# A change to a kernel

A Trainium2 kernel in raw Bass. Each change is traced through the code before it is run; then its result is given, and at the end why.

## The inputs

From the reference program:

~~~python
D_MODEL = 1024
BATCH = 1
SEQ = 2048
DEPTH = 1
N_MIXERS = 4
EPS = 1e-6
Q_BLOCK = 128
CHUNK = 64
ML_HEADS = 8
ML_DV = D_MODEL // ML_HEADS
ML_DQK = D_MODEL // (2 * ML_HEADS)
SB_HEADS = 16
SB_DH = D_MODEL // SB_HEADS
FX_HEADS = 16
FX_DH = D_MODEL // FX_HEADS
GLA_HEADS = 4
GLA_DK = D_MODEL // (2 * GLA_HEADS)
GLA_DV = D_MODEL // GLA_HEADS
GLA_RANK = 16
GLA_TAU = 16.0
D_FF = ((8 * D_MODEL + 3 * 256 - 1) // (3 * 256)) * 256
ML_IN = 2 * ML_HEADS * ML_DQK + 2 * ML_HEADS * ML_DV + 2 * ML_HEADS
SB_IN = 3 * SB_HEADS * SB_DH
FX_IN = 4 * FX_HEADS * FX_DH + FX_HEADS
GLA_IN = 2 * GLA_HEADS * GLA_DK + 2 * GLA_HEADS * GLA_DV + GLA_RANK
kernel_name = 'hybrid_mlstm_stickbreak_fox_gla_trunk'
_drawn_inputs = setup_inputs
def setup_inputs(seed: int = 0) -> dict:
    key = jax.random.key(seed)
    keys = jax.random.split(key, 26)
    f32 = jnp.float32
    def nrm(i, shape, scale):
        return jax.random.normal(keys[i], shape, f32) * scale
    n_ml = len(range(0, DEPTH, N_MIXERS))
    n_sb = len(range(1, DEPTH, N_MIXERS))
    n_fx = len(range(2, DEPTH, N_MIXERS))
    n_gla = len(range(3, DEPTH, N_MIXERS))
    d = D_MODEL
    ml_b_if = jnp.concatenate([
        jnp.broadcast_to(nrm(10, (n_ml, ML_HEADS), 0.1), (n_ml, ML_HEADS)),
        jnp.linspace(3.0, 6.0, ML_HEADS, dtype=f32)[None, :] + nrm(11, (n_ml, ML_HEADS), 0.1)], axis=-1)
    return {
        'x': nrm(0, (BATCH, SEQ, d), 1.0),
        'mix_norm_g': 1.0 + nrm(1, (DEPTH, d), 0.05),
        'ffn_norm_g': 1.0 + nrm(2, (DEPTH, d), 0.05),
        'ffn_w_gate': nrm(3, (DEPTH, d, D_FF), d ** -0.5),
        'ffn_w_up': nrm(4, (DEPTH, d, D_FF), d ** -0.5),
        'ffn_w_down': nrm(5, (DEPTH, D_FF, d), D_FF ** -0.5),
        'ml_w_in': nrm(6, (n_ml, d, ML_IN), d ** -0.5),
        'ml_b_if': ml_b_if,
        'ml_norm_g': 1.0 + nrm(7, (n_ml, ML_HEADS * ML_DV), 0.05),
        'ml_w_out': nrm(8, (n_ml, ML_HEADS * ML_DV, d), (ML_HEADS * ML_DV) ** -0.5),
        'sb_w_in': nrm(9, (n_sb, d, SB_IN), d ** -0.5),
        'sb_w_out': nrm(12, (n_sb, SB_HEADS * SB_DH, d), (SB_HEADS * SB_DH) ** -0.5),
        'fx_w_in': nrm(13, (n_fx, d, FX_IN), d ** -0.5),
        'fx_b_f': jnp.linspace(2.0, 5.0, FX_HEADS, dtype=f32)[None, :] + nrm(14, (n_fx, FX_HEADS), 0.1),
        'fx_q_norm_g': 1.0 + nrm(15, (n_fx, FX_DH), 0.05),
        'fx_k_norm_g': 1.0 + nrm(16, (n_fx, FX_DH), 0.05),
        'fx_w_out': nrm(17, (n_fx, FX_HEADS * FX_DH, d), (FX_HEADS * FX_DH) ** -0.5),
        'gla_w_in': nrm(18, (n_gla, d, GLA_IN), d ** -0.5),
        'gla_w_gate_up': nrm(19, (n_gla, GLA_RANK, GLA_HEADS * GLA_DK), GLA_RANK ** -0.5),
        'gla_b_gate': nrm(20, (n_gla, GLA_HEADS * GLA_DK), 0.1),
        'gla_norm_g': 1.0 + nrm(21, (n_gla, GLA_HEADS * GLA_DV), 0.05),
        'gla_w_out': nrm(22, (n_gla, GLA_HEADS * GLA_DV, d), (GLA_HEADS * GLA_DV) ** -0.5),
    }
def setup_inputs(seed=0):
    import zlib
    import numpy as np
    out = dict(_drawn_inputs(seed))
    spreads = {}
    factors = {}
    for name, (base, spread) in spreads.items():
        noise = np.random.default_rng([zlib.crc32(name.encode()), seed]).standard_normal(out[name].shape)
        drawn = base * np.exp(spread * noise) if base else spread * noise
        out[name] = jnp.asarray(drawn.astype(out[name].dtype))
    for name, factor in factors.items():
        out[name] = (out[name] * factor).astype(out[name].dtype)
    return out
~~~

## The kernel

This version passes the check below. Parts that the changes do not touch are left out, as marked.

~~~python
from contextlib import ExitStack
import concourse.bass as bass
from concourse import mybir
F32 = mybir.dt.float32
F32R = mybir.dt.float32r
BF16 = mybir.dt.bfloat16
ALU = mybir.AluOpType
ACT = mybir.ActivationFunctionType
AX_X = mybir.AxisListType.X
P = 128
D = 1024
SEQ = 2048
HEADS = 8
DV = D // HEADS
DQK = D // (2 * HEADS)
FF = 2816
EPS = 1e-6
KD = D // P
# ... lines 19 to 21 left out
NB = 512
TBS = TOK // NB
VW = DV + 1
# ... lines 25 to 62 left out
def mlstm_layer(nc, x, mix_norm_g, ffn_norm_g, w_gate, w_up, w_down, w_in, b_if, norm_g, w_out, out):
# ... lines 64 to 70 left out
    with ExitStack() as ctx:
        def sem(name):
            return ctx.enter_context(nc.semaphore(name))
# ... lines 74 to 86 left out
        KB = 1024
        r_u = region(64 * KB)
        u_hi = place("u_hi", r_u, [P, TBS, KD, NB], F32R)
        u_lo = place("u_lo", r_u + 32 * KB, [P, TBS, KD, NB], F32R)
        r_v = region(TILES * HEADS * VW * 4)
        v1 = place("v1", r_v, [P, TILES, HEADS, VW], F32)
# ... lines 93 to 95 left out
        hg = place("hg", r_q, [P, KD, TOK], F32)
        wo1 = [place("wo1_hi", r_q, [P, KD, NB], F32R), place("wo1_lo", r_q + 16 * KB, [P, KD, NB], F32R)]
        gain1 = place("gain1", r_q + 12 * KB, [P, D], F32)
        r_a = region(16 * KB)
        wp_hi = [place(f"wp_hi{s}", r_a + 8 * KB * s, [P, KD, P], F32R) for s in range(2)]
        wp_lo = [place(f"wp_lo{s}", r_a + 8 * KB * s + 4 * KB, [P, KD, P], F32R) for s in range(2)]
# ... lines 102 to 106 left out
        raw = [place(f"raw{s}", r_b + 8 * KB * s, [P, KD, 2 * P], F32) for s in range(2)]
        r_c = region(28 * KB + HEADS * VW * 4)
# ... lines 109 to 116 left out
        if_w = place("if_w", r_c + 12 * KB, [P, KD, P], F32R)
        raw_first = place("raw_first", r_c + 24 * KB, [P, KD, 2 * P], F32)
        v_st = place("v_st", r_c, [P, 2, NB], F32)
        dmat = place("dmat", r_c + 12 * KB, [P, HEADS, P], F32)
        hrow = place("hrow", r_c + 16 * KB, [P, HEADS, DV], F32)
        qkc = place("qkc", r_c + 20 * KB, [P, QK_BLOCKS, P], F32)
        kw = place("kw", r_c + 24 * KB, [P, HEADS, DQK], F32)
        qw = place("qw", r_c + 26 * KB, [P, 4, P], F32)
        num = place("num", r_c + 28 * KB, [P, HEADS, VW], F32)
        wo0 = [place("wo0_hi", r_c, [P, KD, NB], F32R), place("wo0_lo", r_c + 16 * KB, [P, KD, NB], F32R)]
        wo = [wo0, wo1]
        wo_raw = [place("wo0_raw", r_c + 16 * KB, [P, KD, NB], F32), place("wo1_raw", r_q + 16 * KB, [P, KD, NB], F32)]
        t23_op = place("t23_op", r_c, [P, 2, 2, 4, NB], F32R)
        t4_op = place("t4_op", r_v, [P, 4, 2, 4, P], F32R)
        raw_f = [[place(f"raw_f{f}{s}", (r_b if f == 0 else r_q + 24 * KB) + 4 * KB * s, [P, KD, P], F32)
# ... lines 132 to 145 left out
        state = small("state", [P, 4, VW])
# ... lines 147 to 152 left out
        if_raw = small("if_raw", [P, KD, 2 * HEADS])
# ... lines 154 to 167 left out
        ps = ctx.enter_context(nc.psum_tensor("ps", [P, 8, NB], F32))
        ops_hbm = nc.dram_tensor("ops_hbm", [HALVES, 7, GROUPS, P, NB], F32, kind="Internal").ap()
        h_hbm = nc.dram_tensor("h_hbm", [SEQ // P, P, D], F32, kind="Internal").ap()
        def banks(b, n=1):
            return ps[:, b:b + n, :].rearrange("p b n -> p (b n)")
# ... lines 173 to 182 left out
        h_stored = [sem(f"h_stored{i}") for i in range(TILES)]
        res_loaded = [sem(f"res_loaded{s}") for s in range(4)]
        bias_loaded = sem("bias_loaded")
        out_stored = sem("out_stored")
        last_stored = sem("last_stored")
        const_pool = sem("const_pool")
        const_dve = sem("const_dve")
        prep_done = sem("prep_done")
        pool_passed = sem("pool_passed")
        dve_passed = sem("dve_passed")
        sp_passed = sem("sp_passed")
        ssq_done = sem("ssq_done")
        var_done = sem("var_done")
        lnv_done = sem("lnv_done")
        rstd0_done = sem("rstd0_done")
        rstd_step = sem("rstd_step")
        xn_done = sem("xn_done")
        xt_done = sem("xt_done")
        uhi_done = sem("uhi_done")
        ulo_done = sem("ulo_done")
        split_hi = sem("split_hi")
        split_lo = sem("split_lo")
        if_hi_done = sem("if_hi_done")
        if_lo_done = sem("if_lo_done")
        if_done = sem("if_done")
        proj_done = sem("proj_done")
        qk_kept = sem("qk_kept")
        v_staged = sem("v_staged")
        vt_done = sem("vt_done")
        v_kept = sem("v_kept")
        gate_dve = sem("gate_dve")
        gate_act = sem("gate_act")
        colt_turned = sem("colt_turned")
        colt_kept = sem("colt_kept")
        qkc_ready = sem("qkc_ready")
        wint_spread = sem("wint_spread")
        darg_done = sem("darg_done")
        k_turned = sem("k_turned")
        dmat_done = sem("dmat_done")
        dec_done = sem("dec_done")
        qw_done = sem("qw_done")
# ... lines 224 to 230 stand in the diff
        sq_done = sem("sq_done")
        post_step = sem("post_step")
        hln_done = sem("hln_done")
        hrs_done = sem("hrs_done")
        h_done = sem("h_done")
        h_turned = sem("h_turned")
        ht_kept = sem("ht_kept")
        o_step = sem("o_step")
        o_gated = sem("o_gated")
        hg0_done = sem("hg0_done")
        hg1_done = sem("hg1_done")
        wohi_done = sem("wohi_done")
        wolo_done = sem("wolo_done")
        hghi_done = sem("hghi_done")
        hglo_done = sem("hglo_done")
        outp_done = sem("outp_done")
        res_added = sem("res_added")
        t_made = sem("t_made")
        t_made_pool = sem("t_made_pool")
        turned2 = sem("turned2")
        op_hi_done = sem("op_hi_done")
        op_lo_done = sem("op_lo_done")
        w_summed = sem("w_summed")
        w_hi_done = sem("w_hi_done")
        w_lo_done = sem("w_lo_done")
        fed = sem("fed")
        kept_act = sem("kept_act")
        kept_dve = sem("kept_dve")
        t_summed = sem("t_summed")
        e_hi_done = sem("e_hi_done")
        ea_lo_done = sem("ea_lo_done")
        e_lo_done = sem("e_lo_done")
        drained = sem("drained")
        added = sem("added")
        quad_done = sem("quad_done")
        def past(count):
            return count + 1
        def start_at_one(engine, *counters):
            for counter in counters:
                engine.sem_inc(counter, 1)
        def tile_of(i):
            return i // 4, slice((i % 4) * P, (i % 4) * P + P)
        def four(ap):
            return ap.rearrange("p (k n) -> p k n", k=4)
        def feed_source(q, s):
            f0, f1 = raw_f[0][s], raw_f[1][s]
            lower, upper = slice(0, 4), slice(4, 8)
# ... lines 278 to 291 left out
        def unit_read(n):
            b = unit_bank(n)
            if n < 4:
                return banks(b, 2).rearrange("p (k t) -> p k t", k=KD)
            part = (n - 4) % 3
            if part == 0:
                return banks(b, 2).rearrange("p (k t) -> p k t", k=KD)
# ... lines 299 to 301 left out
        def unit_home(n, lo):
# ... lines 303 to 306 left out
            now = slice(p * P, p * P + P)
# ... lines 308 to 321 left out
        def head_values(c):
            return v1[:, c, :, 0:DV]
        @block.sync
        def _(sp):
            def load_out(jj):
                for s in range(2):
                    rows = slice(4 * s, 4 * s + 4)
# ... lines 329 to 336 left out
            for h in range(HALVES):
# ... lines 338 to 390 left out
                def load_down(i):
                    kind, a, b, _ = DOWN_LOADS[i]
                    cols_ = slice(NB, 2 * NB) if kind[2] == "2" else slice(0, NB)
# ... lines 394 to 437 left out
        def _(pool):
# ... lines 439 to 452 left out
            nc.gpsimd.memset(state[:, :, :], 0.0).then_inc(const_pool, 1)
# ... lines 454 to 463 left out
            def set_ones():
                nc.gpsimd.memset(v1[:, :, :, DV:VW], 1.0).then_inc(prep_done, 1)
# ... lines 466 to 472 left out
            for h in range(HALVES):
                def squares(c):
                    pool.wait_ge(num_kept, h * 16 + c * 2 + 2)
                    pool.wait_ge(h_turned, past(h * 8 + c))
                    nc.gpsimd.tensor_tensor(hrow[:, :, :], num[:, :, 0:DV], num[:, :, 0:DV], ALU.mult)\
# ... lines 478 to 517 left out
                def store_out(first, half, after, rows=2):
                    cols_ = slice(half * NB, half * NB + NB)
# ... lines 520 to 537 left out
        def _(act):
# ... lines 539 to 546 left out
            def norm_hi(i, cols_, bank):
                act.wait_ge(xt_done, past(i + 1))
                t, now = cols_
                nc.scalar.copy(u_hi[:, t, :, now], banks(bank, 2).rearrange("p (k t) -> p k t", k=KD))\
                    .then_inc(uhi_done, 1)
            def split_block(h, b):
# ... lines 553 to 556 left out
                nc.scalar.copy(wp_hi[b % 2][:, :, :], src[:, :, at:at + P]).then_inc(split_hi, 1)
# ... lines 558 to 565 left out
            def split_beside(h, c, s):
                act.wait_ge(proj_done, past(h * PJ + c * 2 + (groups_until(VB) + 1 - s)))
                act.wait_ge(raw_loaded[s], h * (16 * RAW) + c * 16 + 16 * (RAW_VB + 2 - s))
                nc.scalar.copy(wp_hi[s][:, :, :], raw[s][:, :, 0:P]).then_inc(split_hi, 1)
            def split_out(h, jj, s):
                act.wait_ge(wo_loaded[s], h * 32 + 16 * (jj + 1))
                rows = slice(4 * s, 4 * s + 4)
                nc.scalar.copy(wo[jj][0][:, rows, :], wo_raw[jj][:, rows, :]).then_inc(wohi_done, 1)
            start_at_one(act, qk_kept, v_staged, ht_kept, o_gated)
            act.wait_ge(const_pool, EPS_SET)
            for h in range(HALVES):
# ... lines 577 to 592 left out
                nc.scalar.copy(if_w[:, :, :].rearrange("p k (a c) -> p k a c", c=32)[:, :, 0:2, 0:HEADS],
                               if_raw[:, :, :].rearrange("p k (a c) -> p k a c", a=2)).then_inc(if_hi_done, 1)
                def gate_part(b):
# ... lines 596 to 600 left out
                    if b == 3:
# ... lines 602 to 604 left out
                        nc.scalar.copy(negm[0:HEADS, :], t4[:, :]).then_inc(gate_act, 1)
# ... lines 606 to 609 left out
                        nc.scalar.copy(wint[0:HEADS, :], t2[:, :]).then_inc(gate_act, 1)
                def keep_qk(b, t, n):
                    act.wait_ge(proj_done, past(h * PJ + n + 1))
                    nc.scalar.mul(qk[:, b, t * NB:t * NB + NB], banks(2 * (b % 2) + t),
                                  1.0 if b < 4 else float(DQK) ** -0.5).then_inc(qk_kept, 1)
                act.wait_ge(const_dve, 1)
                keep_qk(0, 0, 0)
                keep_qk(1, 0, 1)
                keep_qk(0, 1, 2)
                split_block(h, 2)
                gate_part(1)
                keep_qk(1, 1, 3)
                for b in range(2, QK_BLOCKS):
                    split_block(h, b + 1)
                    gate_part(b)
                    for t in range(TBS):
                        keep_qk(b, t, 2 * b + t)
                def stage_v(i, s):
                    act.wait_ge(proj_done, past(h * PJ + i + (groups_until(VA) + 1)))
                    if s is None:
                        act.wait_ge(vt_done, past(h * 16 + max(0, i - 1)))
                        s = i % 2
                    else:
                        act.wait_ge(vt_done, past(h * 16 + i - 1))
                    nc.scalar.copy(v_st[:, s, :], banks(s)).then_inc(v_staged, 1)
                def copy_qk(c):
                    nc.scalar.copy(qkc[:, :, :], qk[:, :, bass.ds(c * P, P)]).then_inc(qkc_ready, 1)
                act.wait_ge(colt_turned, h + 1)
                act.wait_ge(gate_dve, h * 13 + 13)
                act.wait_ge(gate_act, h * 7 + 7)
                act.wait_ge(qk_kept, past(h * 16 + 16))
                split_block(h, VA + 1)
                for b in range(VA, VB - 1):
                    stage_v(b - VA, None)
                    split_block(h, b + 2)
                copy_qk(h * 0)
                def decay_matrix(c):
                    act.wait_ge(darg_done, h * 8 + c + 1)
                    for i in range(HEADS):
                        nc.scalar.activation(dmat[:, i, :], ps[:, 4 + i // 4, (i % 4) * P:(i % 4) * P + P], ACT.Exp,
                                             bias=colt[:, c, i:i + 1]).then_inc(dmat_done, 1)
                def head_rstd(c):
                    act.wait_ge(post_step, h * 88 + c * 11 + 7)
# ... lines 653 to 663 stand in the diff
                        .then_inc(ht_kept, 1)
                def sigmoid(j, bank, dst):
                    act.wait_ge(proj_done, past(h * PJ + j + (groups_until(OA) + 1)))
                    nc.scalar.activation(banks(bank), banks(bank), ACT.Exp, scale=-1.0).then_inc(o_step, 1)
                    act.wait_ge(o_step, h * 32 + j * 2 + 1)
                    nc.scalar.activation(banks(bank), banks(bank), ACT.Ln, bias=1.0).then_inc(o_step, 1)
                    act.wait_ge(o_step, h * 32 + j * 2 + 2)
                    nc.scalar.activation(dst, banks(bank), ACT.Exp, scale=-1.0).then_inc(o_gated, 1)
                def sigmoid_kept(j, bank):
                    sigmoid(j, bank, qk[:, bass.ds(j, 1), 0:NB].rearrange("p a n -> p (a n)"))
                def chunk(c, is_first, v_before, v_beside, is_last=False):
                    if v_before:
                        stage_v(c * 2 + (V_BLOCKS - 1), 1)
                    decay_matrix(c)
# ... lines 678 to 687 stand in the diff
                        copy_qk(c + 1)
                    if v_beside:
                        stage_v(c * 2 + V_BLOCKS, 0)
                    else:
                        sigmoid_kept(c * 2 - 8, 0)
                    split_beside(h, c, 0)
                    head_rstd(c)
                act.wait_ge(colt_kept, h + 1)
                chunk(0, True, True, True)
                with act.Fori(1, TILES // 2) as c:
                    chunk(c, False, True, True)
                chunk(TILES // 2, False, True, False)
                with act.Fori(TILES // 2 + 1, TILES - 1) as c:
                    chunk(c, False, False, False)
                chunk(TILES - 1, False, False, False, True)
                sigmoid_kept(O_BLOCKS - 1, 1)
                keep_turned(TILES - 1)
                def split_gated(i):
                    t, now = tile_of(i)
                    nc.scalar.copy(u_hi[:, t, :, now], hg[:, :, i * P:i * P + P]).then_inc(hghi_done, 1)
                for u in range(OB, UNITS):
                    i = u - OB
                    if u + 1 < UNITS:
                        split_block(h, u + 1)
                    if i in (1, 2, 3, 4):
                        act.wait_ge(hg0_done, h * 8 + 8)
                        act.wait_ge(proj_done, past(h * PJ + groups_until(OB)))
                        split_gated(i - 1)
                    if i in (5, 6):
                        split_out(h, 0, i - 5)
                    sigmoid(O_BLOCKS + i, i % 2, banks(i % 2))
                act.wait_ge(hg1_done, past(h * 8 + 8))
                for i in range(TILES // 2, TILES):
                    split_gated(i)
                split_out(h, 1, 0)
                split_out(h, 1, 1)
                def feed_hi(n, q):
                    s, slot = q % 2, q % RING
                    if q < 4:
                        act.wait_ge(raw_f_loaded[0][s], h * (16 * GROUPS) + n * 16 + 16)
                    elif q >= 12:
# ... lines 729 to 734 left out
                    nc.scalar.copy(four(ring[slot][:, 0, :]), feed_source(q, s)).then_inc(w_hi_done, 1)
# ... lines 736 to 740 left out
                def op_hi(n):
                    act.wait_ge(turned2, h * OP_UNITS + n + 1)
                    nc.scalar.copy(unit_home(n, 0), unit_read(n)).then_inc(op_hi_done, 1)
                def first_kept(s):
                    act.wait_ge(fed, h * NF + s + 1)
                    act.wait_ge(h_stored[4], h * 16 + 16)
                    nc.scalar.copy(kept[0][s][:, :], banks(2 + s)).then_inc(kept_act, 1)
# ... lines 748 to 767 left out
                def drain_hi(e):
# ... lines 769 to 774 left out
                    nc.scalar.copy(ring[e % 3][:, 0, :], g_in[e % 4][:, :]).then_inc(e_hi_done, 1)
# ... lines 776 to 784 left out
                    nc.scalar.copy(ring[3 + e % 3][:, 0, :], drain_source(e)[:, :]).then_inc(e_hi_done, 1)
                def feed_kept(n, q, b, is_second):
# ... lines 787 to 797 left out
                    if q == 0:
                        if b == 0:
                            act.wait_ge(ops_stored[0], h * 672 + n * 56)
                        elif not is_second:
                            act.wait_ge(ops_stored[1], h * 560 + n * 56 - 56)
                    if q in (0, 1):
                        nc.scalar.copy(kept[b][q][:, :], banks(x0 + q)).then_inc(kept_act, 1)
# ... lines 805 to 807 left out
                    if q in (4, 5):
                        nc.scalar.copy(kept[b][q - 2][:, :], banks(x0 + q - 4)).then_inc(kept_act, 1)
                    if q in (6, 7):
                        v0 = 0 if b == 0 else 6
                        nc.scalar.copy(kept[b][q - 2][:, :], banks(v0 + q - 6)).then_inc(kept_act, 1)
# ... lines 813 to 820 left out
                def feed_group(n, b, is_second=False):
                    last = isinstance(n, int) and n == GROUPS - 1
                    for q in range(14):
# ... lines 824 to 826 left out
                        elif not last:
                            feed_hi(n + 1, q - RING)
                        elif q >= 10 and q < 13:
# ... lines 830 to 843 left out
        def _(dve):
# ... lines 845 to 861 left out
            def norm_lo(i, cols_, bank):
                dve.wait_ge(uhi_done, i + 1)
                t, now = cols_
                nc.vector.tensor_tensor(u_lo[:, t, :, now], banks(bank, 2).rearrange("p (k t) -> p k t", k=KD),
# ... lines 866 to 884 left out
            def split_out(h, jj, s):
                dve.wait_ge(wohi_done, h * 4 + 2 * jj + s + 1)
                rows = slice(4 * s, 4 * s + 4)
                nc.vector.tensor_tensor(wo[jj][1][:, rows, :], wo_raw[jj][:, rows, :],
                                        wo[jj][0][:, rows, :].bitcast(F32), ALU.subtract).then_inc(wolo_done, 1)
            start_at_one(dve, split_lo, if_lo_done, h_done, ulo_done, v_kept, state_done, sd_done, hg1_done,
# ... lines 891 to 894 left out
            for h in range(HALVES):
# ... lines 896 to 915 left out
                def gate_part(b):
# ... lines 917 to 964 left out
                        nc.vector.tensor_tensor(wint[32:32 + HEADS, :], t2[:, :], wint[0:HEADS, :].bitcast(F32),
                                                ALU.subtract).then_inc(gate_dve, 1)
                    if b == 7:
                        dve.wait_ge(colt_turned, h + 1)
                        nc.vector.tensor_copy(colt[:, :, :],
                                              ps[:, 6:8, :].rearrange("p b (c n) -> p (b c) n", n=P)[:, :, 0:72])\
                            .then_inc(colt_kept, 1)
                for b in range(QK_BLOCKS):
                    if b > 0:
                        split_block(h, b + 1)
                    gate_part(b)
                dve.wait_ge(prep_done, h * 5 + 5)
                def keep_v(i, head, s, t):
                    dve.wait_ge(vt_done, past(h * 16 + i + 1))
                    where = v1[:, 4 * t:4 * t + 4, :, 0:DV]
                    if isinstance(head, int):
                        where = where[:, :, head, :]
                    else:
                        where = where[:, :, bass.ds(head, 1), :].rearrange("p c a n -> p (c a) n")
                    nc.vector.tensor_copy(where, banks(s).rearrange("p (c n) -> p c n", n=P)).then_inc(v_kept, 1)
                split_block(h, VA + 1)
                for b in range(VA, VB - 1):
                    split_block(h, b + 2)
                    keep_v(b - VA, b - VA, b % 2, 0)
                def weigh(c):
                    dve.wait_ge(wint_spread, h * 8 + c + 1)
                    nc.vector.tensor_copy(dec[:, :], banks(2).rearrange("p (g t) -> p g t", t=P)[:, :, P - 1])\
                        .then_inc(dec_done, 1)
                    dve.wait_ge(qkc_ready, h * 8 + c + 1)
                    nc.vector.tensor_tensor(qw[:, :, :], banks(2).rearrange("p (g t) -> p g t", t=P), qkc[:, 0:4, :],
                                            ALU.mult).then_inc(qw_done, 1)
                    dve.wait_ge(k_turned, h * 8 + c + 1)
                    nc.vector.tensor_tensor(kw[:, :, :], banks(3).rearrange("p (i n) -> p i n", n=DQK),
                                            colt[:, c, 32:32 + HEADS].unsqueeze(2).broadcast_to([P, HEADS, DQK]),
                                            ALU.mult).then_inc(kw_done, 1)
                def weigh_scores(c, q):
                    dve.wait_ge(s_done, h * 8 + c + 1)
                    dve.wait_ge(dmat_done, h * 64 + c * 8 + 4 * q + 4)
                    heads = dmat[:, 4 * q:4 * q + 4, :].rearrange("p (g a) t -> p g a t", a=2)
                    nc.vector.tensor_tensor(heads, ps[:, 6:8, 2 * q * P:2 * q * P + 2 * P]
# ... lines 1005 to 1015 stand in the diff
                    dve.wait_ge(num_kept, h * 16 + c * 2 + 2)
                    nc.vector.scalar_tensor_tensor(out=hv[:, 0, :], in0=num[:, :, DV], scalar=-1.0,
                                                   in1=colt[:, c, 64:64 + HEADS], op0=ALU.mult, op1=ALU.max)\
                        .then_inc(post_step, 1)
                    dve.wait_ge(post_step, p0 + 1)
                    nc.vector.tensor_tensor(hv[:, 0, :], hv[:, 0, :], num[:, :, DV], ALU.max).then_inc(post_step, 1)
                    dve.wait_ge(post_step, p0 + 2)
                    nc.vector.reciprocal(hv[:, 1, :], hv[:, 0, :]).then_inc(post_step, 1)
                    dve.wait_ge(sq_done, h * 8 + c + 1)
                    nc.vector.tensor_reduce(hv[:, 2, :], hrow[:, :, :], AX_X, ALU.add).then_inc(post_step, 1)
                    dve.wait_ge(post_step, p0 + 4)
                    nc.vector.tensor_tensor(hv[:, 3, :], hv[:, 1, :], hv[:, 1, :], ALU.mult).then_inc(post_step, 1)
                    dve.wait_ge(post_step, p0 + 5)
                    nc.vector.tensor_tensor(hv[:, 4, :], hv[:, 3, :], hv[:, 2, :], ALU.mult).then_inc(post_step, 1)
                    dve.wait_ge(post_step, p0 + 6)
                    nc.vector.tensor_scalar(hv[:, 5, :], hv[:, 4, :], 1.0 / DV, EPS, ALU.mult, ALU.add)\
                        .then_inc(post_step, 1)
                def head_scale_b(c):
                    p0 = h * 88 + c * 11
                    dve.wait_ge(hrs_done, h * 8 + c + 1)
                    nc.vector.tensor_tensor(hv[:, 8, :], hv[:, 7, :], hv[:, 7, :], ALU.mult).then_inc(post_step, 1)
                    dve.wait_ge(post_step, p0 + 8)
                    nc.vector.scalar_tensor_tensor(out=hv[:, 9, :], in0=hv[:, 8, :], scalar=-0.5, in1=hv[:, 5, :],
                                                   op0=ALU.mult, op1=ALU.mult).then_inc(post_step, 1)
                    dve.wait_ge(post_step, p0 + 9)
                    nc.vector.scalar_tensor_tensor(out=hv[:, 8, :], in0=hv[:, 9, :], scalar=1.5, in1=hv[:, 7, :],
                                                   op0=ALU.add, op1=ALU.mult).then_inc(post_step, 1)
                    dve.wait_ge(post_step, p0 + 10)
                    nc.vector.tensor_tensor(hv[:, 0, :], hv[:, 8, :], hv[:, 1, :], ALU.mult).then_inc(post_step, 1)
                    dve.wait_ge(post_step, p0 + 11)
                    nc.vector.tensor_tensor(hrow[:, :, :], num[:, :, 0:DV],
                                            hv[:, 0, :].unsqueeze(2).broadcast_to([P, HEADS, DV]), ALU.mult)\
                        .then_inc(h_done, 1)
                def chunk(c, v_before, v_beside):
                    weigh(c)
                    if v_before:
                        if isinstance(c, int):
                            keep_v(2 * c + 7, (2 * c + 7) % V_BLOCKS, 1, 0 if c == 0 else 1)
                        else:
                            keep_v(c * 2 + 7, c * 2 - 1, 1, 1)
# ... lines 1056 to 1063 left out
                    if v_beside:
# ... lines 1065 to 1071 left out
                def gate_heads(i, t, sig):
                    return nc.vector.scalar_tensor_tensor(
                        out=hg[:, i, t * NB:t * NB + NB].rearrange("p (c n) -> p c n", n=P),
                        in0=v1[:, 4 * t:4 * t + 4, i, 0:DV], scalar=head_g[:, i:i + 1],
# ... lines 1076 to 1109 left out
                def feed_sums(n, q):
                    s = q % 2
                    f0, f1 = raw_f[0][s], raw_f[1][s]
                    lower, upper = slice(0, 4), slice(4, 8)
# ... lines 1114 to 1243 left out
                def add_product(i):
# ... lines 1245 to 1247 left out
                    for j in range(4) if i == 6 else (0, 2):
# ... lines 1249 to 1256 left out
                        nc.vector.tensor_tensor(rows, ps[:, bank + j:bank + j + n, :], rows, ALU.add).then_inc(added, 1)
# ... lines 1258 to 1297 left out
                def feed_group(n, b, is_second=False):
                    last = isinstance(n, int) and n == GROUPS - 1
                    for q in range(14):
# ... lines 1301 to 1303 left out
                        elif not last:
                            feed_lo(n + 1, q - RING)
                        elif q >= 10 and q < 13:
# ... lines 1307 to 1321 left out
        def _(pe):
# ... lines 1323 to 1329 left out
            def turn_rows(src, bank, turned):
                for k in range(KD):
                    last = pe.transpose(ps[:, bank + k // 4, (k % 4) * P:(k % 4) * P + P], src[:, k * P:k * P + P],
                                        ident[:, :])
                last.then_inc(turned, 1)
            def project(s, bank, t, k0=0, k1=KD):
                for k in range(k0, k1):
                    wh, wl = wp_hi[s][:, k, :], wp_lo[s][:, k, :]
                    pe.matmul(banks(bank), wh, u_lo[:, t, k, :], start=(k == 0), stop=False, skip_group_check=True)
                    pe.matmul(banks(bank), wh, u_hi[:, t, k, :], start=False, stop=False, skip_group_check=True)
                    last = pe.matmul(banks(bank), wl, u_hi[:, t, k, :], start=False, stop=(k == KD - 1),
                                     skip_group_check=True)
                if k1 == KD:
# ... lines 1343 to 1345 left out
            for h in range(HALVES):
# ... lines 1347 to 1351 left out
                if h == 0:
# ... lines 1353 to 1358 left out
                    project(0, 0, 0, 3, KD)
# ... lines 1360 to 1363 left out
                    project(1, 2, 0, 3, KD)
# ... lines 1365 to 1369 left out
                    pe.wait_ge(split_lo, past(h * SP_ + 2))
                    project(1, 2, 0)
                    pe.wait_ge(added, past(h * 16))
                pe.wait_ge(if_lo_done, past(h + 1))
                for t in range(TBS):
                    pe.wait_ge(ulo_done, past(h * TILES + TILES - 1 + t))
                    for k in range(KD):
                        for u in (u_lo, u_hi):
                            last = pe.matmul(banks(4 + t), if_w[:, k, :], u[:, t, k, :],
                                             start=(k == 0 and u is u_lo), stop=(k == KD - 1 and u is u_hi))
                last.then_inc(if_done, 1)
                project(0, 1, 1)
                project(1, 3, 1)
                with pe.Fori(1, QK_BLOCKS // 2) as j:
                    for s in range(2):
                        pe.wait_ge(split_lo, past(h * SP_ + j * 2 + s + 1))
                        pe.wait_ge(qk_kept, past(h * 16 + j * 4 + (s - 1)))
                        for t in range(TBS):
                            project(s, 2 * s + t, t)
                pe.wait_ge(gate_act, h * 7 + 7)
                for c in range(TILES):
                    last = pe.transpose(ps[:, 6 + c // 4, (c % 4) * P:(c % 4) * P + P], cols[:, c * P:c * P + P],
                                        ident[:, :])
                last.then_inc(colt_turned, 1)
                pe.wait_ge(qk_kept, past(h * 16 + 14))
                def turn_v(i, s):
                    pe.wait_ge(v_staged, past(h * 16 + i + 1))
                    for q in range(4):
                        last = pe.transpose(ps[:, s, q * P:q * P + P], v_st[:, s, q * P:q * P + P], ident[:, :])
                    last.then_inc(vt_done, 1)
                def v_unit(j, s, is_first):
                    pe.wait_ge(split_lo, past(h * SP_ + j * 2 + (VA + s + 1)))
                    if not is_first:
                        pe.wait_ge(v_kept, past(h * 16 + j * 2 + s - 1))
                    project(s, s, 0, 0, KD // 2)
                    if s == 1 or not is_first:
                        turn_v(j * 2 + s - 1, 1 - s)
                    project(s, s, 0, KD // 2, KD)
                v_unit(0, 0, True)
                v_unit(0, 1, True)
# ... lines 1410 to 1418 stand in the diff
                                         start=(g == 0), stop=(g == 3), skip_group_check=True)
                    last.then_inc(wint_spread, 1)
                    for half in range(2):
                        pe.matmul(banks(4 + half), ident_b[:, :], mask[:, :, :].rearrange("p a t -> p (a t)"),
                                  start=True, stop=False, skip_group_check=True)
                        for i in range(4):
                            last = pe.matmul(ps[:, 4 + half, i * P:i * P + P], pick[:, 4 * half + i, :], negm[:, now],
                                             start=False, stop=(i == 3), skip_group_check=True)
                    last.then_inc(darg_done, 1)
                    pe.wait_ge(qkc_ready, h * 8 + c + 1)
# ... lines 1429 to 1472 stand in the diff
                    for i in range(HEADS):
                        last = pe.transpose(ps[:, 4 + i // 4, (i % 4) * P:(i % 4) * P + P], hrow[:, i, :],
                                            ident[:, :])
                    last.then_inc(h_turned, 1)
                def beside(c, s, k0, k1, v_before, v_beside):
                    if k0 == 0:
                        pe.wait_ge(split_lo, past(h * SP_ + c * 2 + (VB + s + 1)))
                        if v_before:
                            pe.wait_ge(v_kept, past(h * 16 + c * 2 + (V_BLOCKS - 1 + s)))
                        else:
                            pe.wait_ge(o_gated, past(h * 16 + c * 2 - 9 + s))
                    project(s, s, 1 if v_beside else 0, k0, k1)
# ... lines 1485 to 1508 stand in the diff
                    beside(c, 1, 4, KD, v_before, v_beside)
                pe.wait_ge(qk_kept, past(h * 16 + 16))
                pe.wait_ge(gate_dve, h * 13 + 13)
                pe.wait_ge(colt_kept, h + 1)
                pe.wait_ge(const_pool, CONST_SET)
                pe.wait_ge(const_dve, 2)
                for c in range(TILES):
                    chunk(c, c == 0, c <= TILES // 2, c < TILES // 2)
                def o_unit(j, s, is_first):
                    pe.wait_ge(split_lo, past(h * SP_ + j * 2 + (OB + s + 1)))
                    if is_first:
                        pe.wait_ge(o_gated, past(h * 16 + O_BLOCKS - 1 + s))
                    else:
                        pe.wait_ge(hg1_done, past(h * 8 + j * 2 - 1 + s))
                    project(s, s, 1, 0, KD // 2)
                    if is_first and s == 0:
                        pe.wait_ge(ht_kept, past(h * 8 + TILES - 1))
                        turn_heads(TILES - 1)
                    project(s, s, 1, KD // 2, KD)
                o_unit(0, 0, True)
                o_unit(0, 1, True)
                with pe.Fori(1, O_BLOCKS // 2) as j:
                    o_unit(j, 0, False)
                    o_unit(j, 1, False)
                def out_group(a, i, jj):
                    m = jj * TILES + a
                    t, now = tile_of(i)
                    if jj == 0:
                        pe.wait_ge(hglo_done, h * 8 + i + 1)
                    if jj == 1:
                        pe.wait_ge(res_added, h * 16 + (5 + a if a < 2 else TILES + a - 1))
                    elif m >= 4:
                        pe.wait_ge(res_added, h * 16 + m - 3)
                    elif m >= 2:
                        pe.wait_ge(hg1_done, past(h * 8 + 8))
                    three_passes(banks(out_bank(a, jj)), [(u_hi[:, t, k, now], u_lo[:, t, k, now], wo[jj][0][:, k, :],
                                                 wo[jj][1][:, k, :]) for k in range(KD)]).then_inc(outp_done, 1)
                def turn_four(src, bank):
                    for k in range(4):
                        last = pe.transpose(ps[:, bank, k * P:k * P + P], src[:, k * P:k * P + P], ident[:, :])
                    return last
                def turn_unit(n):
# ... lines 1551 to 1565 left out
                    elif part == 1:
# ... lines 1567 to 1571 left out
                pe.wait_ge(state_done, past(h * 32 + 32))
# ... lines 1573 to 1589 left out
                def feed(n, q, b):
# ... lines 1591 to 1606 left out
                    for k in range(4):
                        wh, wl = ring[slot][:, 0, k * P:k * P + P], ring[slot][:, 1, k * P:k * P + P]
                        pe.matmul(banks(bank), wh, moved(kind, 1, k), start=(fresh and k == 0), stop=False,
                                  skip_group_check=True)
                        pe.matmul(banks(bank), wh, moved(kind, 0, k), start=False, stop=False, skip_group_check=True)
                        last = pe.matmul(banks(bank), wl, moved(kind, 0, k), start=False, stop=(k == 3),
                                         skip_group_check=True)
# ... lines 1614 to 1635 left out
                def drain(e):
# ... lines 1637 to 1644 left out
                    for j in range(4):
                        now = slice(j * P, j * P + P)
                        pe.matmul(banks(bank + j), a[:, 0, now], w[:, 1, :], start=(fresh and n == 0), stop=False,
                                  skip_group_check=True)
                        pe.matmul(banks(bank + j), a[:, 0, now], w[:, 0, :], start=False, stop=False,
                                  skip_group_check=True)
                        last = pe.matmul(banks(bank + j), a[:, 1, now], w[:, 0, :], start=False,
                                         stop=(n == GROUPS - 1), skip_group_check=True)
# ... lines 1653 to 1685 left out
~~~

## The check

Each version is built for the chip and then run in the instruction-level simulator with its race detector on. The run must end, and the outputs must be finite and agree with the reference within bounds. A version can fail by a data race, a semaphore race, a deadlock, NaN or inf, wrong values, a read of memory that it has not written, or a refusal by the build. The simulator fills memory that was never written with NaN and refuses most reads of bytes that still belong to an earlier tile.

## Change 1, to the kernel above

~~~diff
--- before.py
+++ after.py
@@ -224,7 +224,6 @@
         kw_done = sem("kw_done")
         s_done = sem("s_done")
         sd_done = sem("sd_done")
-        upd_done = sem("upd_done")
         n_done = sem("n_done")
         num_kept = sem("num_kept")
         state_done = sem("state_done")
@@ -653,11 +652,12 @@
                     nc.scalar.activation(hv[:, 6, :], hv[:, 5, :], ACT.Ln).then_inc(hln_done, 1)
                     act.wait_ge(hln_done, h * 8 + c + 1)
                     nc.scalar.activation(hv[:, 7, :], hv[:, 6, :], ACT.Exp, scale=-0.5).then_inc(hrs_done, 1)
-                def keep_num(c, q):
+                def keep_num(c):
                     act.wait_ge(h_done, past(h * 8 + c))
-                    act.wait_ge(n_done, h * 16 + c * 2 + q + 1)
-                    nc.scalar.copy(num[:, 4 * q:4 * q + 4, :].rearrange("p (g a) n -> p a g n", a=2),
-                                   ps[:, 6:8, 0:2 * VW].rearrange("p a (g n) -> p a g n", g=2)).then_inc(num_kept, 1)
+                    act.wait_ge(n_done, h * 8 + c + 1)
+                    nc.scalar.copy(num[:, 0:6, :].rearrange("p (g a) n -> p a g n", a=2),
+                                   ps[:, 6:8, 0:3 * VW].rearrange("p a (g n) -> p a g n", g=3)).then_inc(num_kept, 1)
+                    nc.scalar.copy(num[:, 6:8, :], ps[:, 2:4, 2 * VW:3 * VW]).then_inc(num_kept, 1)
                 def keep_turned(c):
                     act.wait_ge(h_turned, past(h * 8 + c + 1))
                     nc.scalar.copy(head_values(c), banks(4, 2).rearrange("p (k t) -> p k t", k=HEADS))\
@@ -678,10 +678,9 @@
                     if not v_before:
                         sigmoid_kept(c * 2 - 9, 1)
                     split_beside(h, c, 1)
-                    keep_num(c, 0)
+                    keep_num(c)
                     if not is_first:
                         keep_turned(c - 1)
-                    keep_num(c, 1)
                     if not is_last:
                         act.wait_ge(s_done, h * 8 + c + 1)
                         act.wait_ge(qw_done, h * 8 + c + 1)
@@ -1005,11 +1004,10 @@
                                             .rearrange("p a (g t) -> p g a t", g=2),
                                             heads, ALU.mult).then_inc(sd_done, 1)
                 def update_state(c, g):
-                    if g % 2 == 0:
-                        dve.wait_ge(n_done, h * 16 + c * 2 + g // 2 + 1)
-                    dve.wait_ge(upd_done, h * 32 + c * 4 + g + 1)
+                    if g == 0:
+                        dve.wait_ge(n_done, h * 8 + c + 1)
                     nc.vector.scalar_tensor_tensor(out=state[:, g, :], in0=state[:, g, :], scalar=dec[:, g:g + 1],
-                                                   in1=ps[:, 3 - g % 2, 0:VW],
+                                                   in1=ps[:, 2 + g // 2, (g % 2) * VW:(g % 2) * VW + VW],
                                                    op0=ALU.mult, op1=ALU.add).then_inc(state_done, 1)
                 def head_scale_a(c):
                     p0 = h * 88 + c * 11
@@ -1410,9 +1408,11 @@
                 with pe.Fori(1, V_BLOCKS // 2) as j:
                     v_unit(j, 0, False)
                     v_unit(j, 1, False)
-                def spread(c):
+                def spread(c, is_first):
                     now = bass.ds(c * P, P)
                     pe.wait_ge(state_done, past(h * 32 + c * 4))
+                    if not is_first:
+                        pe.wait_ge(num_kept, h * 16 + c * 2)
                     for g in range(4):
                         pair = pick[:, :, :].rearrange("p h c -> p (h c)")[:, 2 * g * P + DQK:2 * g * P + DQK + P]
                         last = pe.matmul(ps[:, 2, g * P:g * P + P], pair, wint[:, now],
@@ -1429,44 +1429,35 @@
                     for g in range(4):
                         last = pe.transpose(ps[:, 3, g * P:g * P + P], qkc[:, 4 + g, :], ident[:, :])
                     last.then_inc(k_turned, 1)
-                def scores(c, is_first):
-                    if not is_first:
-                        pe.wait_ge(num_kept, h * 16 + c * 2)
+                def scores(c):
                     for g in range(4):
                         for a in range(2):
                             r = slice(64 * a, 64 * a + 64)
                             last = pe.matmul(ps[:, 6 + a, g * P:g * P + P], qkc[r, 4 + g, :],
                                              qkc[r, g, :], start=True, stop=True, skip_group_check=True)
                     last.then_inc(s_done, 1)
-                def state_sum(c, g):
-                    if g == 0:
-                        pe.wait_ge(kw_done, h * 8 + c + 1)
-                    elif g == 1:
-                        pe.wait_ge(qw_done, h * 8 + c + 1)
-                        pe.wait_ge(dec_done, h * 8 + c + 1)
-                    else:
-                        pe.wait_ge(state_done, past(h * 32 + c * 4 + (g - 1)))
-                    for a in range(2):
-                        last = pe.matmul(ps[64 * a:64 * a + 64, 3 - g % 2, 0:VW], kw[:, 2 * g + a, :],
-                                         v1[:, c, 2 * g + a, :], start=True, stop=True, skip_group_check=True)
-                    last.then_inc(upd_done, 1)
-                def outputs(c, q):
-                    if q == 1:
-                        pe.wait_ge(num_kept, h * 16 + c * 2 + 1)
-                    else:
-                        pe.wait_ge(sd_done, past(h * 16 + c * 2 + 2))
-                        pe.wait_ge(qw_done, h * 8 + c + 1)
-                    for g in (2 * q, 2 * q + 1):
-                        w = slice((g % 2) * VW, (g % 2) * VW + VW)
+                def state_sums(c):
+                    pe.wait_ge(kw_done, h * 8 + c + 1)
+                    pe.wait_ge(qw_done, h * 8 + c + 1)
+                    pe.wait_ge(dec_done, h * 8 + c + 1)
+                    for g in range(4):
+                        for a in range(2):
+                            pe.matmul(ps[64 * a:64 * a + 64, 2 + g // 2, (g % 2) * VW:(g % 2) * VW + VW],
+                                      kw[:, 2 * g + a, :], v1[:, c, 2 * g + a, :], start=(g % 2 == 0), stop=True,
+                                      skip_group_check=True)
+                def outputs(c):
+                    pe.wait_ge(sd_done, past(h * 16 + c * 2 + 2))
+                    def home(g, a):
+                        return ps[:, 6 + a, g * VW:g * VW + VW] if g < 3 else ps[:, 2 + a, 2 * VW:3 * VW]
+                    for g in range(4):
                         for a in range(2):
                             r = slice(64 * a, 64 * a + 64)
-                            pe.matmul(ps[:, 6 + a, w], qw[r, g, :], state[r, g, :], start=(g % 2 == 0), stop=False,
+                            pe.matmul(home(g, a), qw[r, g, :], state[r, g, :], start=(g == 0), stop=False,
                                       skip_group_check=True)
-                    for g in (2 * q, 2 * q + 1):
-                        w = slice((g % 2) * VW, (g % 2) * VW + VW)
+                    for g in range(4):
                         for a in range(2):
-                            last = pe.matmul(ps[:, 6 + a, w], dmat[:, 2 * g + a, :], v1[:, c, 2 * g + a, :],
-                                             start=False, stop=(g % 2 == 1), skip_group_check=True)
+                            last = pe.matmul(home(g, a), dmat[:, 2 * g + a, :], v1[:, c, 2 * g + a, :],
+                                             start=False, stop=True, skip_group_check=True)
                     last.then_inc(n_done, 1)
                 def turn_heads(c):
                     pe.wait_ge(h_done, past(h * 8 + c + 1))
@@ -1485,24 +1476,19 @@
                 def chunk(c, is_first, v_before, v_beside):
                     if not is_first:
                         pe.wait_ge(ht_kept, past(h * 8 + c - 1))
-                    spread(c)
-                    scores(c, is_first)
+                    spread(c, is_first)
+                    scores(c)
                     if v_before:
                         turn_v(c * 2 + (V_BLOCKS - 1), 1)
                     beside(c, 0, 0, 3, v_before, v_beside)
                     if c in (0, TILES // 2):
                         pe.wait_ge(v_kept, past(h * 16 + c * 2 + V_BLOCKS))
-                    state_sum(c, 0)
-                    state_sum(c, 1)
-                    outputs(c, 0)
+                    state_sums(c)
+                    outputs(c)
                     if not is_first:
                         pe.wait_ge(dmat_done, h * 64 + c * 8 + 8)
                         turn_heads(c - 1)
-                    beside(c, 0, 3, 5, v_before, v_beside)
-                    state_sum(c, 2)
-                    state_sum(c, 3)
-                    outputs(c, 1)
-                    beside(c, 0, 5, KD, v_before, v_beside)
+                    beside(c, 0, 3, KD, v_before, v_beside)
                     beside(c, 1, 0, 4, v_before, v_beside)
                     if v_beside:
                         turn_v(c * 2 + V_BLOCKS, 0)
~~~

### Trace

1. The diff, hunk by hunk.
   - Names: `upd_done` goes away.
   - ScalarE `keep_num(c)`: waits `n_done` at `h * 8 + c + 1`. It copies heads 0 to 5 from banks 6 and 7 (columns 0:387) and heads 6, 7 from banks 2 and 3 (columns 258:387). Two `num_kept` increments.
   - ScalarE `chunk`: one `keep_num(c)`, then `keep_turned(c - 1)`.
   - VectorE `update_state`: one `n_done` wait, at `g == 0`; reads bank `2 + g // 2`, columns `(g % 2) * 129` onward.
   - TensorE `spread(c, is_first)`: takes over the `num_kept` wait from `scores`.
   - TensorE `state_sums`, `outputs`: four state products in banks 2 and 3; numerators in banks 6, 7, with group 3 in banks 2, 3; one `n_done`.
   - TensorE `chunk`: one pass of sums and outputs; `beside(c, 0, 3, KD, ...)` replaces two pieces.

2. Shapes. `VW` is 129, so three groups end at column 387 of 512 in one bank. `num[:, 0:6, :]` becomes `[P, 2, 3, 129]`, as does the PSUM side. `num[:, 6:8, :]` is `[P, 2, 129]` against `ps[:, 2:4, 258:387]`. Head `2g + a` at g = 3 is 6 for a = 0 (bank 2) and 7 for a = 1 (bank 3). The mapping agrees.

3. Do the written-bits lose anything in banks 2 and 3? In `state_sums`, `start=(g % 2 == 0)`. g = 0 clears bank 2, partitions 0 to 63 for a = 0 and 64 to 127 for a = 1; g = 1 then overwrites columns 129:258. g = 2 and g = 3 do the same in bank 3. The Trainium skill's PSUM page says that such a start clears the whole bank's bits on the written quadrants, not its data. All four quadrants of both banks are therefore clear at columns 258:387. The g = 3 numerator with `start=False` overwrites there, and its `dmat` matmul adds. No later start touches those banks in the chunk.

4. Banks 6 and 7: g = 0 has `start=True` on all partitions, and g = 1, 2 use disjoint columns whose bits are clear. The second loop adds to all. K = 64 row tiles a = 0 and a = 1 go to banks 6 and 7, or 2 and 3, never one bank at once across row tiles. The M = 64 pairs in `state_sums` share a bank but are column tiles over the same rows, in different quadrants.

5. Is bank 2 or 3 overwritten while read? `spread` fills bank 2, and `k_turned` bank 3. VectorE reads them for `dec`, `qw`, `kw`; `state_sums` waits `kw_done`, `qw_done`, `dec_done` at `h * 8 + c + 1`. For the next chunk, `spread` waits `state_done` at `past(h * 32 + c * 4)`, all four updates, and `num_kept` at `h * 16 + c * 2`, both copies. At c = 1, h = 0 those are 5 and 2; at c = 7 they are 29 and 14. The removed `scores` wait is thereby earlier on the same queue.

6. c = 0 of the second half skips `num_kept`. `turn_heads(TILES - 1)` waited `h_done`, whose producer follows VectorE's wait for `num_kept` at `h * 16 + c * 2 + 2`, so both final copies had finished before that TensorE point.

7. Removed waits: `upd_done` proved the sums complete. The single `n_done` sits on a later matmul, and the TensorE page says matmuls start and end in program order, so it covers them. The old `state_done` waits protected reused bank space; four sums now have four places. `outputs` reads old `state`, which VectorE changes only after `n_done`. The `qw_done` wait of `outputs` is held by `state_sums` just before it. `sd_done` still precedes writes to banks 6, 7.

8. Deadlock over c = 0, 1 and 7? In the earlier version `outputs(c, 0)` needed both `sd_done` increments, and update 0 needed the first `n_done`. So in VectorE's unchanged order both score products precede update 0. TensorE can reach `n_done` without any update of the same chunk. ScalarE's `keep_num(c)` needs `h_done` of c - 1, which follows `head_rstd(c - 1)` at the end of its previous chunk. `keep_turned(c - 1)` needs `turn_heads`, after `outputs(c)`, and `outputs` waits for nothing ScalarE does after `keep_num`. No cycle appears.

9. Counts: `n_done` rises by 8 per half, matching `h * 8 + c + 1` on ScalarE and VectorE. `num_kept` still rises by 16, so Pool's and VectorE's `+ 2` waits mean both copies. Each counter has one incrementing engine.

10. Does anything separate ScalarE's new read of banks 2, 3 from `update_state`? Both sides wait for `n_done`, and neither waits for the other's read in this chunk. VectorE could not have waited for `num_kept` at + 2 before updates 0 and 1, because the old second `outputs` needed those updates. So the reads can overlap: VectorE at columns 0:258, ScalarE at 258:387. The PSUM page warns that two engines reading one bank and quadrant together raise a collision on silicon. Here both only read, at disjoint columns, and TensorE's writes are ordered on both sides (step 5). No byte has an unordered write, yet a detector that counts any concurrent bank use would object.

11. Operands: `scalar_tensor_tensor` takes one PSUM input, `state` is SBUF, and the fp32 copies go from PSUM to SBUF. `num` rewriting is held by `h_done`; `kw`, `qw`, `dmat` readers all precede `n_done`.

12. Values, counts and liveness hold. The riskiest access is `ps[:, 2:4, 2 * VW:3 * VW]` on ScalarE beside `update_state`. Against writes it is closed by `pe.wait_ge(num_kept, h * 16 + c * 2)` and the `n_done` wait; against the other reader nothing closes it, and a bank conflict is the one plausible failure. A pass is expected by a narrow margin, because no conflicting write exists.

Verdict before the run: it passes the check (chance of passing: 57 in 100).

### Result

The version failed with a data race.

~~~text
PsumBankConflict: PSUM bank conflict (core 0): Activation READ(ps) and the earlier DVE READ(ps) both use PSUM bank 2, partitions 0-31, and nothing orders them: the earlier instruction is DVE instruction #95 and engine Activation is only synchronized with DVE instructions through #92.
Prior Instruction I-4991 : DVE TensorScalarPtr out=[dt.float32@state_170_set+129:[[516, 128], [1, 129]]] in=[dt.float32@state_170_set+129:[[516, 128], [1, 129]], dt.float32@dec_183_set+1:[[4, 128], [1, 1]], dt.float32@ps_set+1153:[[4096, 128], [1, 129]]] op0=AluOpType.mult reverse0=False op1=AluOpType.add reverse1=False apply_transpose=False is_tensor_scalar_addr=False is_scalar_tensor_tensor=True is_tensor_tensor_scan=False negate_second_output=False  update:S[state_done]++1
Current Instruction I-1776 : ACT TensorCopy out=[dt.float32@num_90_set+774:[[1032, 128], [1, 258]]] in=[dt.float32@ps_set+1282:[[4096, 128], [512, 2], [1, 129]]]  update:S[num_kept]++1
~~~

## Trying a fix

Step 10 found this fault. DVE reads `ps_set+1153`, bank 2 column 129, for `state_170_set+129`; Activation reads `ps_set+1282`, column 258. DVE #95 lies beyond Activation's synchronized #92. Updates 0 and 1 must precede the copy; updates 2 and 3 can follow it.

~~~diff
--- before.py
+++ after.py
@@ -658,4 +658,5 @@
                     nc.scalar.copy(num[:, 0:6, :].rearrange("p (g a) n -> p a g n", a=2),
                                    ps[:, 6:8, 0:3 * VW].rearrange("p a (g n) -> p a g n", g=3)).then_inc(num_kept, 1)
+                    act.wait_ge(state_done, past(h * 32 + c * 4 + 2))
                     nc.scalar.copy(num[:, 6:8, :], ps[:, 2:4, 2 * VW:3 * VW]).then_inc(num_kept, 1)
                 def keep_turned(c):
@@ -1007,4 +1008,6 @@
                     if g == 0:
                         dve.wait_ge(n_done, h * 8 + c + 1)
+                    if g == 2:
+                        dve.wait_ge(num_kept, h * 16 + c * 2 + 2)
                     nc.vector.scalar_tensor_tensor(out=state[:, g, :], in0=state[:, g, :], scalar=dec[:, g:g + 1],
                                                    in1=ps[:, 2 + g // 2, (g % 2) * VW:(g % 2) * VW + VW],
~~~

The copy starts after the bank 2 updates and ends before the bank 3 updates. The count includes the initial one in `state_done`. The earlier handshakes put updates 0 and 1 before any wait for both copies, and the previous `h_done` before update 2, so no cycle is expected. The left-out VectorE order could still hold a dependence on `keep_turned`; that deadlock, or another hidden bank conflict, is the remaining risk. Chance of passing: 86 in 100.

The patched version passed the check.

The run confirms that the patched version meets the check, with no bank conflict and no deadlock; it was not run on a chip. The patch cures the fault. It gives up the overlap of the second copy with all four updates: updates 0 and 1 come before it, updates 2 and 3 after it. The rule asks only that the copy and each update of a shared bank be ordered one way or the other. That updates 0 and 1 "must precede the copy" is therefore not the rule's demand. The patch chose that order to avoid a wait cycle, and the printed lines do not show whether the copy could come first. Neither hunk was tested alone. The forecast named the left-out VectorE order as a risk; the run ended without the deadlock. No other printed place needs the same mend.

## Why change 1 failed

The rule is from the Trainium skill's PSUM page: ScalarE and VectorE reads of one bank and quadrant at the same time raise `PSUM_COLLISION` on silicon, disjoint columns included, and mostly return wrong data. Before the change the two readers were apart by bank: `keep_num` read `ps[:, 6:8, 0:2 * VW]`, and `update_state` read `ps[:, 3 - g % 2, 0:VW]`, banks 2 and 3.

The trace in hindsight. Step 10 found the exact pair and even cited the collision, then treated it as harmless: "Here both only read, at disjoint columns". Step 12 made that the ground for a pass: "because no conflicting write exists". The assumption was that a conflict needs a write. The PSUM page counts reads against reads too, and the check reported this bank conflict as a data race.

Two printed lines decided it beforehand: `act.wait_ge(n_done, h * 8 + c + 1)` and, under `if g == 0:`, `dve.wait_ge(n_done, h * 8 + c + 1)`, with no wait of either reader on the other between them and the reads.

Step 5's `state_done` and `num_kept` waits hold, but they only order both readers before the next `spread`. The patched version adds waits on the same two counters between the readers themselves.

To carry over. When a change packs results for two reading engines into one PSUM bank and quadrant, look for something that orders the two reads, either a wait of one reader on the other or a chain of waits through a third engine. Disjoint columns and the absence of a write do not make simultaneous access to a bank and quadrant safe.
